# A change to a kernel

A Trainium2 kernel in Tile. Each change is traced through the code before it is run; then its result is given, and at the end why.

## The inputs

From the reference program:

~~~python
D_MODEL = 1024
BATCH = 1
SEQ = 256
DEPTH = 2
GRID_W = 64
ROPE_THETA = 10000.0
Q_BLOCK = 128
EPS = 1e-6
GQA_HEADS = 8
GQA_KV_HEADS = 2
GQA_GROUP = GQA_HEADS // GQA_KV_HEADS
GQA_HEAD_DIM = D_MODEL // 16
GQA_Q_W = GQA_HEADS * GQA_HEAD_DIM
GQA_KV_W = GQA_KV_HEADS * GQA_HEAD_DIM
MLA_HEADS = 8
MLA_NOPE_DIM = D_MODEL // 16
MLA_ROPE_DIM = D_MODEL // 32
MLA_V_DIM = D_MODEL // 16
MLA_QK_DIM = MLA_NOPE_DIM + MLA_ROPE_DIM
MLA_Q_RANK = (3 * D_MODEL) // 8
MLA_KV_RANK = D_MODEL // 4
MLA_OUT_W = MLA_HEADS * MLA_V_DIM
D_FF = 4 * D_MODEL
SPLIT_SIZES = (GQA_Q_W, GQA_KV_W, GQA_KV_W, MLA_Q_RANK, MLA_KV_RANK, MLA_ROPE_DIM, 2 * D_MODEL)
IN_W = sum(SPLIT_SIZES)
SPLIT_POINTS = [int(v) for v in np.cumsum(SPLIT_SIZES)[:-1]]
CHUNK = 64
RET_HEADS = 4
RET_DK = 64
RET_DV = 64
RET_THETA = 10000.0
DIFF_HEADS = 4
DIFF_DK = 64
DIFF_DV = 2 * DIFF_DK
ROPE_THETA_2 = 500000.0
ROPE_DIMS = DIFF_DK // 4
GLA_HEADS = 4
GLA_DK = 32
GLA_DV = 64
GLA_RANK = 16
N_GROUPS = 8
def setup_inputs(seed=0):
    out = dict(first_inputs(seed))
    for name, value in second_inputs(seed + 1).items():
        if name != "x":
            out[name + "_2"] = value
    return out
def setup_inputs(seed=0):
    import zlib
    import numpy as np
    out = dict(_drawn_inputs(seed))
    spreads = {}
    factors = {'b_mod_2': 2.992,
     'norm1_g_2': 8.0,
     'norm2_g_2': 5.113,
     'ret_norm_g_2': 8.0,
     'diff_q_g_2': 8.0,
     'diff_k_g_2': 8.0,
     'lam_q1_2': 8.0,
     'lam_k1_2': 8.0,
     'lam_q2_2': 8.0,
     'lam_k2_2': 8.0,
     'diff_sub_g_2': 8.0,
     'gla_w_a2_2': 3.653,
     'gla_b_a_2': 8.0,
     'gla_norm_g_2': 8.0,
     'router_b_2': 3.259}
    for name, (base, spread) in spreads.items():
        noise = np.random.default_rng([zlib.crc32(name.encode()), seed]).standard_normal(out[name].shape)
        drawn = base * np.exp(spread * noise) if base else spread * noise
        out[name] = jnp.asarray(drawn.astype(out[name].dtype))
    for name, factor in factors.items():
        out[name] = (out[name] * factor).astype(out[name].dtype)
    return out
~~~

## The kernel

This version passes the check below. Parts that the changes do not touch are left out, as marked.

~~~python
import math
from contextlib import ExitStack
import numpy as np
import concourse.bass as bass
import concourse.tile as tile
from concourse import mybir
from concourse._compat import with_exitstack
F = mybir.dt.float32
R = mybir.dt.float32r
BF = mybir.dt.bfloat16
I32 = mybir.dt.int32
U8 = mybir.dt.uint8
# ... lines 13 to 15 left out
PSUM = bass.MemoryType.PSUM
S, D, DEPTH, DFF = 256, 1024, 2, 4096
EPS = 1e-6
NE, NG, CAP = 32, 8, 64
NBLK = 8
# ... lines 21 to 80 left out
        same = (i[:, None] // blk) == (i[None, :] // blk)
# ... lines 82 to 116 left out
def build(ctx, tc, I, out, cols, cols2, dbg=None):
# ... lines 118 to 122 left out
    wk = ctx.enter_context(tc.tile_pool(name="wk", bufs=1))
# ... lines 124 to 134 left out
        return wk.tile([128, w], dt, name=name, tag="sm%d" % w, bufs=6)
    def t2(shape=(128, 512), dt=F, name="t2"):
        return wk.tile(list(shape), dt, name=name, tag="t2", bufs=NT2)
# ... lines 138 to 143 left out
    tiles, when = {}, {}
# ... lines 145 to 171 left out
    def slot(name, shape, dt=F):
        st["work"] += 1
        assert st["live"] + st["work"] <= NSLOT, (name, st)
        return big.tile(shape, dt, name=name, tag="slot", bufs=NSLOT)
    def free(n=1):
# ... lines 177 to 291 left out
    def load_rows():
        for nm, w in ROWS:
            o = ROFF[nm][0]
            src = I[nm]
            nc.sync.dma_start(rows[:, :, o:o + w], bass.AP(tensor=src.tensor, offset=src.offset, ap=[[0, 128], [w, DEPTH], [1, w]]))
# ... lines 297 to 612 left out
        before = next_norm(norm_steps(x_chunk, None, 8, uh, ul, V(l, "pre_mix_g") if l else put_col(st["first"])), 2 if l else 1)
# ... lines 614 to 895 left out
        before = next_norm(norm_steps(x_chunk, None, 8, uh, ul, V(l, "pre_ffn_g")))
# ... lines 897 to 944 left out
    router = cst.tile([128, 8, NE], F, name="router")
    rbias = cst.tile([128, NE], F, name="rbias")
    wa2 = cst.tile([16, 2, 128], F, name="wa2")
    pos_i = cst.tile([128, 2], I32, name="pos_i")
    def load_second():
        nc.sync.dma_start(router, rows_of(I["router_w_2"]))
        nc.sync.dma_start(g2run, I["norm2_g_2"].rearrange("l (p k) -> p l k", p=128))
        nc.sync.dma_start(rbias, I["router_b_2"][None, :].to_broadcast([128, NE]))
# ... lines 953 to 1017 left out
    def stream_second(l):
# ... lines 1019 to 1025 left out
        for i in range(NE // 2):
            for nm, src, k, n in (("g", I["w_gate_2"], 8, 512), ("u", I["w_up_2"], 8, 512), ("d", I["w_down_2"], 4, 1024)):
                for e in (2 * i, 2 * i + 1):
                    add("e%s%d_%d" % (nm, l, e), (kp if nm == "d" and i == NE // 2 - 1 else rows_of)(src[l, e]), k, n, "turns" if nm in TURNS and i == NE // 2 - 1 else None)
# ... lines 1030 to 1051 left out
    def second_mix(l):
# ... lines 1053 to 1078 left out
        before = next_norm(norm_steps(x_hat(DA[:, :2048].rearrange("p (t e) -> p t e", t=2)), None, 8, hh, hl, a1, ms(0)))
# ... lines 1080 to 1417 left out
        ra = t2((128, 8, NE), name="ra")
        dve.scalar_tensor_tensor(a2, modr[:, l, 1], 1.0, g2run[:, l], op0=OP.add, op1=OP.mult)
        pool.tensor_tensor(ra, router, a2[:, :, None].to_broadcast([128, 8, NE]), op=OP.mult)
# ... lines 1421 to 1436 left out
    def list_past(cnt, pl3, wg3, nblk_i, eid_i, ov):
# ... lines 1438 to 1446 left out
        idx = K("iota1")[:, :NBLK][:, :, None].to_broadcast([128, NBLK, NE])
        o = [t2((128, NBLK, NE), name="o%d" % j) for j in range(3)]
        for j in range(3):
            dve.scalar_tensor_tensor(ss[j], run_, j + 1.0, ss[j], op0=OP.add, op1=OP.mult)
            dve.tensor_tensor(o[j], ss[j][:, None, :].to_broadcast([128, NBLK, NE]), idx, op=OP.is_equal)
        o1, o2 = o[0], t2((128, NBLK, NE), name="ow")
# ... lines 1453 to 1459 left out
        dve.tensor_tensor(o2, o1, K("eidx")[:, None, :].to_broadcast([128, NBLK, NE]), op=OP.mult)
        dve.tensor_reduce(eid, o2, axis=AX.X, op=OP.add)
        dve.tensor_copy(eid_i, eid)
        for t in range(2):
            for j, src in enumerate((pl3, wg3)):
                dve.tensor_tensor(o2, o1, src[:, t][:, None, :].to_broadcast([128, NBLK, NE]), op=OP.mult)
                dve.tensor_reduce(ov[:, j, t], o2, axis=AX.X, op=OP.add)
            dve.tensor_tensor(ov[:, 0, t], ov[:, 0, t], bs, op=OP.subtract)
    def second_moe(l):
# ... lines 1469 to 1488 left out
        for k in range(8):
            mm(p[:, :NE], b2[:, k:k + 1].to_broadcast([128, 128]), router[:, k], k == 0, k == 7)
        rb = small(32, name="rb")
        dve.tensor_copy(rb, p[:, :NE])
# ... lines 1493 to 1519 left out
        dve.scalar_tensor_tensor(bi.rearrange("p (t e) -> p t e", t=2), th.rearrange("p (t e) -> p t e", t=2), 0.5,
                                 rbias[:, None, :].to_broadcast([128, 2, NE]), op0=OP.mult, op1=OP.add)
# ... lines 1522 to 1558 left out
        w3 = lambda a: a.rearrange("p (t e) -> p t e", t=2)
        dve.tensor_reduce(den, w3(wgt), axis=AX.X, op=OP.add)
        dve.reciprocal(rd, den)
        dve.tensor_tensor(w3(wgt), w3(wgt), rd[:, :, None].to_broadcast([128, 2, NE]), op=OP.mult)
        p = bank()
        mm(p[:, 0:64], tri, sel, True)
        mm(p[:, 32:64], ones, sel[:, 0:32], False, True)
        plc, cnt = B64("plc"), small(32, name="cnt")
        dve.scalar_tensor_tensor(plc, p[:, 0:64], 1.0, sel, op0=OP.add, op1=OP.mult)
        p = bank()
        mm(p[:, 0:32], ones, sel[:, 0:32], True)
        mm(p[:, 0:32], ones, sel[:, 32:64], False, True)
        act.activation(cnt, p[:, 0:32], AF.Copy)
        dump("wgt%d" % l, wgt)
        dump("plc%d" % l, plc)
        iota1 = K("iota1")
        pl3, wg3 = w3(plc), w3(wgt)
        nblk_i = wk.tile([128, 1], I32, name="nblk_i", tag="nblk", bufs=1)
        eid_i = wk.tile([128, NBLK], I32, name="eid_i", tag="eidi", bufs=1)
        ov = wk.tile([128, 2, 2, NBLK], F, name="ov", tag="ov", bufs=1)
        def hot(i):
            A = slice(2 * i, 2 * i + 2)
            oh, og = t2((128, 2, 2, 64), name="oh"), t2((128, 2, 2, 64), name="ohg")
            dve.tensor_tensor(oh, iota1[:, :64][:, None, None, :].to_broadcast([128, 2, 2, 64]),
                              pl3[:, :, A][:, :, :, None].to_broadcast([128, 2, 2, 64]), op=OP.is_equal)
            pool.tensor_tensor(og, oh, wg3[:, :, A][:, :, :, None].to_broadcast([128, 2, 2, 64]), op=OP.mult)
            oh, og = [z.rearrange("p t e s -> p t (e s)") for z in (oh, og)]
            return oh, og
        def place(oh, og, between=None):
            hg = []
            for k0 in (0, 4):
                p = bank()
                h_ = quarter("wh").rearrange("p (k s) -> p k s", k=4)
                hg += [h_[:, k] for k in range(4)]
                for k in range(k0, k0 + 4):
                    o = p[:, (k - k0) * 128:(k - k0 + 1) * 128]
                    for t in range(2):
                        mm(o, xr[t][k // 4][:, k % 4], oh[:, t], t == 0, t == 1)
                for k in range(k0, k0 + 4):
                    o = p[:, (k - k0) * 128:(k - k0 + 1) * 128]
                    if k % 2:
                        dve.tensor_scalar(hg[k], o, a2[:, k:k + 1], b2[:, k:k + 1], op0=OP.mult, op1=OP.add)
                    else:
                        act.activation(hg[k], o, AF.Identity, scale=a2[:, k:k + 1], bias=b2[:, k:k + 1])
                if k0 == 0 and between is not None:
                    between()
            p = bank()
            for t in range(2):
                pe.transpose(p[:, t * 128:(t + 1) * 128], oh[:, t], ident)
            for t in range(2):
                mm(p[:, 256:257], og[:, t], ones[:, 0:1], t == 0, t == 1)
            oT, gp = t2((128, 2, 128), R, name="oT"), small(1)
            act.activation(oT, p[:, :256].rearrange("p (t q) -> p t q", t=2), AF.Copy)
            dve.tensor_copy(gp, p[:, 256:257])
            return hg, (oT, gp)
        def evac_y(py, gp, last=False):
            y = [(quarter("wl", R), quarter("wl", R)) for _ in range(2)]
            for h in range(2):
                if last:
                    s = t2(name="yg")
                    dve.scalar_tensor_tensor(s, py[h], gp, g2_[:, h * 512:(h + 1) * 512], op0=OP.mult, op1=OP.mult)
                    to_pair(*y[h], s)
                else:
                    to_pair(*y[h], py[h], gp)
            return y
        acc = []
        def combine(i, oT, y):
            if not acc:
                acc.extend([bank(), bank()] for _ in range(2))
            for h in range(2):
                sl = slice(h * 512, (h + 1) * 512)
                for t in range(2):
                    c = acc[t][h] if i < NE // 2 - 1 else bank()
                    mm(c, oT[:, t], y[h][0], i in (0, NE // 2 - 1))
                    mm(c, oT[:, t], y[h][1], False)
                    if i < NE // 2 - 1:
                        continue
                    dve.tensor_tensor(x[:, t, sl], x[:, t, sl], c, op=OP.add)
                    if l == DEPTH - 1:
                        (act if t else nc.sync).dma_start(out[t * 128:(t + 1) * 128, sl], x[:, t, sl])
# ... lines 1639 to 1645 stand in the diff
                oh, og = t2((128, 2, 64), name="oh"), t2((128, 2, 2, 64), name="ohg")
                for t in range(2):
                    dve.tensor_scalar(oh[:, t], iota1[:, :64], cur[:, 0, t:t + 1], None, op0=OP.is_equal)
                    dve.tensor_scalar(og[:, t], iota1[:, :64][:, None, :].to_broadcast([128, 2, 64]), cur[:, 0, t:t + 1],
                                      cur[:, 1, t:t + 1], op0=OP.is_equal, op1=OP.mult)
                two_i = t2((128, 64), name="two_i")
                dve.tensor_tensor(two_i, ident[:, 0:64], ident[:, 64:128], op=OP.add)
                p = bank()
                hg = t2((128, 8, 64), name="hgp")
                for k in range(8):
                    for t in range(2):
                        mm(p[:, k * 64:(k + 1) * 64], xr[t][k // 4][:, k % 4], oh[:, t], t == 0, t == 1)
                for k in range(8):
                    o = p[:, k * 64:(k + 1) * 64]
                    if k % 2:
                        dve.tensor_scalar(hg[:, k], o, a2[:, k:k + 1], b2[:, k:k + 1], op0=OP.mult, op1=OP.add)
                    else:
                        act.activation(hg[:, k], o, AF.Identity, scale=a2[:, k:k + 1], bias=b2[:, k:k + 1])
                p = bank()
                for t in range(2):
                    pe.transpose(p[:, t * 128:(t + 1) * 128], og[:, t].rearrange("p j s -> p (j s)"), ident)
                oT = t2((128, 2, 128), name="oT")
                act.activation(oT, p[:, :256].rearrange("p (t q) -> p t q", t=2), AF.Copy)
                cnt_ = [0]
                def half(src, j, k, n):
                    b = OV[cnt_[0] % 4 // 2][:, cnt_[0] % 2].rearrange("p (k n) -> p k n", n=n)
                    cnt_[0] += 1
                    w = src[l, bass.ds(e, 1)].rearrange("o (p k) n -> p (o k) n", p=128)
                    nc.sync.dma_start(b, w[:, j * k:(j + 1) * k, :])
                    return b
                pg, pu = bank(), bank()
                for src, o in ((I["w_gate_2"], pg), (I["w_up_2"], pu)):
                    for j in range(2):
                        b = half(src, j, 4, 512)
                        for k in (0, 2):
                            mm(o[0:64], hg[:, j * 4 + k], b[:, k], j == 0 and k == 0, j == 1 and k == 2)
                            mm(o[64:128], hg[:, j * 4 + k + 1], b[:, k + 1], j == 0 and k == 0, j == 1 and k == 2)
                gs_, us_ = t2(name="gs_"), t2(name="us_")
                act.activation(gs_, pg, AF.Copy)
                dve.tensor_copy(us_, pu)
                p = bank()
                for j, a in enumerate((gs_, us_)):
                    for k in range(4):
                        mm(p[:, j * 256 + k * 64:j * 256 + k * 64 + 64], a[:, k::4], two_i, True, True)
                sg, uT = t2((128, 256), name="sg"), t2((128, 4, 64), name="uT")
                act.activation(sg, p[:, :256], AF.Silu)
                dve.tensor_tensor(uT, sg.rearrange("p (k s) -> p k s", k=4), p[:, 256:].rearrange("p (k s) -> p k s", k=4), op=OP.mult)
                py = [bank(), bank()]
                for j in range(2):
                    b = half(I["w_down_2"], j, 2, 1024)
                    for k in range(2):
                        for h in range(2):
                            mm(py[h][h * 64:(h + 1) * 64], uT[:, j * 2 + k], b[:, k, h * 512:(h + 1) * 512], j == 0 and k == 0, j == 1 and k == 1)
                y = quarter("wl")
                act.activation(y[0:64], py[0][0:64], AF.Copy)
                dve.tensor_copy(y[64:128], py[1][64:128])
# ... lines 1702 to 1707 stand in the diff
        pend = None
        for i in range(NE // 2):
            ea, eb = 2 * i, 2 * i + 1
            last = i == NE // 2 - 1
            def two(nm, n, lhs, outs):
                ta, tb_ = tiles["e%s%d_%d" % (nm, l, ea)], tiles["e%s%d_%d" % (nm, l, eb)]
                order = [(k, hf) for k in range(n) for hf in range(len(outs))]
                for k, hf in sorted(order, key=lambda v: v[1]) if last else order:
                    c, o = slice(hf * 512, (hf + 1) * 512), outs[hf]
                    mm(o[0:64], lhs[k][:, 0:64], ta[:, k, c], k == 0, k == n - 1)
                    mm(o[64:128], lhs[k][:, 64:128], tb_[:, k, c], k == 0, k == n - 1)
                done("e%s%d_%d" % (nm, l, ea))
                done("e%s%d_%d" % (nm, l, eb))
            if i == PAST:
                combine(*pend)
                pend = None
                past_places()
            pg, pu = bank(), bank()
            two("g", 8, h2, [pg])
            if i == 0:
                list_past(cnt, pl3, wg3, nblk_i, eid_i, ov)
                g2_ = bcast_row(ms(5))
            sg = t2(name="sg")
            act.activation(sg, pg, AF.Silu)
            if pend is not None:
                combine(*pend)
            if last:
                for t in range(2):
                    for h in range(2):
                        sl = slice(h * 512, (h + 1) * 512)
                        tmp = t2(name="pn")
                        dve.tensor_tensor(tmp, acc[t][h], g2_[:, sl], op=OP.mult)
                        pool.tensor_tensor(x[:, t, sl], x[:, t, sl], tmp, op=OP.add)
            spots = None if last else hot(i + 1)
            two("u", 8, h2, [pu])
            u_, uT = t2(name="u_"), t2((128, 4, 128), name="uT")
            for a in (0, 256) if last else (0,):
                sl = slice(a, a + 256 if last else 512)
                dve.tensor_tensor(u_[:, sl], sg[:, sl], pu[:, sl], op=OP.mult)
            def turn_u(n=1):
                for a in range(0, 4, 4 // n):
                    b = a + 4 // n
                    p = bank()
                    for k in range(a, b):
                        pe.transpose(p[:, k * 128:(k + 1) * 128], u_[:, k * 128:(k + 1) * 128] if last else u_[:, k::4], ident)
                    v = p[:, a * 128:b * 128].rearrange("p (k s) -> p k s", s=128)
                    if a:
                        dve.tensor_copy(uT[:, a:b], v)
                    else:
                        act.activation(uT[:, a:b], v, AF.Copy)
            if last:
                turn_u(2)
                nxt = None, None
            else:
                nxt = place(*spots, turn_u)
            py = [bank(), bank()]
            two("d", 4, [uT[:, k] for k in range(4)], py)
            if i == PAST - 2:
                reserve(2)
            if i == NE // 2 - 2:
                reserve(4)
            pend = (i, oT[0], evac_y(py, oT[1], last))
            h2, oT = nxt
        combine(*pend)
        dump("xo%d" % l, x)
    for l in range(DEPTH):
        stream_first(l)
    for l in range(DEPTH):
        stream_second(l)
    plan()
    st["first"] = load_col(I["pre_mix_g"][0:1, :])
    reserve(5)
    raw = [load_vec(l) for l in range(DEPTH)]
    first_layer(0)
    side.append(tables())
    first_layer(1)
    for _ in side.pop():
        pass
    st["mod"] = 0
    for l in range(DEPTH):
        second_mix(l)
        second_moe(l)
NSLOT = 8
KQ = 2
TK = 4
TURNS = "gud"
WARM = 20
# ... lines 1795 to 1800 stand in the diff
        "w_branch_a", "w_branch_b", "w_o", "w_ffn_up", "w_ffn_down", "pre_mix_g", "post_mix_g", "pre_ffn_g",
        "post_ffn_g", "c_2", "positions_2", "w_mod_2", "b_mod_2", "norm1_g_2", "norm2_g_2", "w_in_2",
        "ret_norm_g_2", "diff_q_g_2", "diff_k_g_2", "lam_q1_2", "lam_k1_2", "lam_q2_2", "lam_k2_2",
        "diff_sub_g_2", "gla_w_a2_2", "gla_b_a_2", "gla_norm_g_2", "w_out_2", "router_w_2", "router_b_2",
        "w_gate_2", "w_up_2", "w_down_2"]
def kernel(**inputs):
    import concourse.bacc as _bacc
    from concourse.bass_utils import run_bass_kernel_spmd as _run
    nc = _bacc.Bacc("TRN2", target_bir_lowering=False, num_devices=1)
    c1, c2, m8, cols, cols2 = constants()
    given = {name: np.ascontiguousarray(inputs[name]) for name in _INS}
    given.update(cst=c1, cst2=c2, m8=m8)
    arrays, aps = {}, {}
    for name, a in given.items():
        arrays["in_" + name] = a
        aps[name] = nc.dram_tensor("in_" + name, a.shape, mybir.dt.from_np(a.dtype), kind="ExternalInput").ap()
    aps["x"] = aps["x"][0]
    out = nc.dram_tensor("out_0", (1, S, D), F, kind="ExternalOutput").ap()
    with tile.TileContext(nc) as tc:
        build(tc, aps, out[0], cols, cols2)
    r = _run(nc, [arrays], core_ids=[0])
    return r.results[0]["out_0"]
~~~

## The check

Each version is built for the chip and then run in the instruction-level simulator with its race detector on. The run must end, and the outputs must be finite and agree with the reference within bounds. A version can fail by a data race, a semaphore race, a deadlock, NaN or inf, wrong values, a read of memory that it has not written, or a refusal by the build. The simulator fills memory that was never written with NaN and refuses most reads of bytes that still belong to an earlier tile. Tile gives a tile its slot at its first write; tiles of one tag take their slots in the order in which the code first writes them, while other ready work may be reordered; a deadlock over slots is found when the kernel is built.

## Change 1, to the kernel above

~~~diff
--- before.py
+++ after.py
@@ -1639,7 +1639,7 @@
         def past_places():
             OV = [slot("OV", [128, 2, 2048]) for _ in range(2)]
             nblk = nc.values_load(nblk_i[0:1, 0:1], min_val=0, max_val=NBLK - 1)
-            with tc.For_i(0, nblk, 1) as iv:
+            def block(iv):
                 e = nc.sync.value_load(eid_i[0:1, bass.ds(iv, 1)], min_val=0, max_val=NE - 1)
                 cur = wk.tile([128, 2, 2], F, name="cur", tag="cur", bufs=1)
                 dve.tensor_copy(cur, ov[:, :, :, bass.ds(iv, 1)].rearrange("p j t o -> p j (t o)"))
@@ -1702,6 +1702,12 @@
                 for h in range(2):
                     for t in range(2):
                         mm(acc[t][h], oT[h * 64:(h + 1) * 64, t], y[h * 64:(h + 1) * 64], False)
+            for j in range(FEW):
+                with tc.If(nblk > j):
+                    block(j)
+            with tc.If(nblk > FEW):
+                with tc.For_i(FEW, nblk, 1) as iv:
+                    block(iv)
             reserve(0)
             free(2)
         h2, oT = place(*hot(0))
@@ -1795,6 +1801,7 @@
 LAG = 1
 MT6 = 9
 PAST = 8
+FEW = 2
 NT2 = 10
 NSPLIT = 4
 _INS = ["x", "w_in", "b_gate", "q_norm_g", "k_norm_g", "q_a_norm_g", "kv_a_norm_g", "w_q_up", "w_kv_up",
~~~

### Trace

1. The diff, hunk by hunk.
- Hunk 1: `with tc.For_i(0, nblk, 1) as iv:` becomes `def block(iv):`. The body is unchanged. It touches `eid_i`, `ov`, tags "cur", "t2" and "slot" (`OV`), `quarter("wl")`, `bank()` and `acc`.
- Hunk 2: `block(0)` under `tc.If(nblk > 0)`, `block(1)` under `tc.If(nblk > 1)`, then `For_i(2, nblk, 1)` nested in `tc.If(nblk > 2)`. The body is traced three times per layer instead of once.
- Hunk 3: `FEW = 2`.

2. Are the same trips run? `nblk` lies in 0..7 (`max_val=NBLK - 1`).
- nblk = 0: all three conditions are false, no trip.
- nblk = 1: block 0. nblk = 2: blocks 0, 1, and `2 > 2` is false.
- nblk = 3: blocks 0, 1, then the loop gives iv = 2.
- nblk = 7: blocks 0, 1, then iv = 2..6.
Each case equals `range(nblk)`, with none repeated or dropped.

3. Indices. `eid_i[0:1, bass.ds(iv, 1)]` and `ov[:, :, :, bass.ds(iv, 1)]` now get the constants 0 and 1, then a register in 2..6. The last dimension has NBLK = 8 columns, so the largest index, 6, is inside. `eid_i` is written whole by `dve.tensor_copy(eid_i, eid)`. `ov[:, j, t]` is written for j, t in 0..1. Both happen in `list_past` at `i == 0`, before `past_places()` at `i == PAST` = 8. The reads find written bytes.

4. Does any block read a tile that only a skippable block writes? Within a call, `cur`, `oh`, `og`, `two_i`, `hg`, `oT`, `gs_`, `us_`, `sg`, `uT` and `y` are each allocated, written and consumed. `two_i` is rebuilt per call from `ident`. After the three constructs only `reserve(0)`, `free(2)` and later users of `acc` remain. A skipped block leaves no unwritten tile for a reader.

5. `OV` is shared by three bodies. `cnt_ = [0]` resets in every call. The six `half` calls give cnt 0..5:
- gate: `OV[0][:,0]`, `OV[0][:,1]`
- up: `OV[1][:,0]`, `OV[1][:,1]`
- down: `4 % 4 // 2 = 0`, so `OV[0][:,0]`, `OV[0][:,1]` again
Each `dma_start(b, ...)` fills 4×512 or 2×1024 = 2048 elements, the whole half, before its matmuls read it. Can block 1's gate load into `OV[0][:,0]` land while block 0's down matmuls still read it? Both go through the same tile handle, so Tile records a write-after-read edge. An `If` body is also scheduled as one unit that does not interleave with instructions outside it. The overwrite is ordered behind those reads.

6. Where do the `OV` tiles get their slots? The first write moves from the loop body into `tc.If(nblk > 0)`. The conditions are nested in value: `nblk > 1` implies `nblk > 0`. A later block therefore never runs without the first. With nblk = 0 nothing touches `OV`. The bodies of `reserve` and `free` are left out; the two `slot` calls and `free(2)` stay outside `block`, so the count is unchanged.

7. Tag "t2" has NT2 = 10 slots. One call takes nine tiles: `oh`, `og`, `two_i`, `hg`, `oT`, `gs_`, `us_`, `sg`, `uT`. Must block 1 hold tiles beside block 0's? Block 0's last t2 readers are the `acc` matmuls on `oT`, inside its own body. All nine are dead when block 1 first writes `oh`. Peak demand stays that of one call. Tag "cur" has `bufs=1`; its readers are the `tensor_scalar` lines early in the call, so the slot is free for the next `tensor_copy`.

8. PSUM. `acc` holds four banks across all bodies, which leaves four of eight. A call takes seven in order: `p`, `p`, `pg`, `pu`, `p`, `py[0]`, `py[1]`. Each is evacuated in the call: into `hg`, `oT`, `gs_`, `us_`, `sg`/`uT`, and `y`. None outlives its body, so tripling the trace adds no live bank. The definition of `bank()` is left out.

9. Accumulation into `acc`. `mm(acc[t][h], oT[h*64:(h+1)*64, t], y[...], False)` never sets the start flag. The Trainium skill, "PSUM — Partial Sum Buffer", states that such a matmul adds where the written bit is set. `combine(0, ...)` started each `acc` bank, and `combine(*pend)` for i = 7 precedes `past_places()`. The start flags inside a block target other banks. The h = 0 and h = 1 matmuls use different row tiles and write different banks, `acc[t][0]` and `acc[t][1]`. The sums arrive in the order 0, 1, 2, …, as before.

10. Registers and control flow. `e = nc.sync.value_load(...)` is made anew in each call and used only by that call's `nc.sync.dma_start`. `nblk` is loaded once outside and read by three comparisons and the loop bound. The Trainium skill does not say whether a dynamic loop inside an `If` or a register start bound of 2 meets a builder limit. The printed lines show no illegal operand.

11. Weighing. No printed line yields a race, a stale read or a changed sum. The riskiest new access is block 1's load into `OV[0][:, 0]` after block 0's down matmuls. It is closed by the write-after-read edge that Tile records on the shared handle from `OV = [slot("OV", ...)]`. The remaining doubt is a build refusal or slot deadlock over tiles spanning conditional bodies. The forecast is a pass.

Verdict before the run: it passes the check (chance of passing: 73 in 100).

### Result

The version passed the check. It also gave the right result on a Trainium2 chip.

## Why change 1 passed

A near version deadlocked:

~~~text
DeadlockException: Deadlock detected!
Tile oh_11378 (needed by I-11366, BassTileConditionalBlock from kernel.py::1707) is waiting for a slot of tag 't2' of pool 'wk' (bufs=10); only 1 of that tag's slots is held (by oT_11308), but this control-flow block can't start until as many are free as its body uses.
If the tiles on a line above must be live at the same time, raise bufs= for their tag or give some of them another tag.
  line 1825, in kernel: with tile.TileContext(nc) as tc:
~~~

From that version to this one:

~~~diff
--- before.py
+++ after.py
@@ -1640,8 +1640,8 @@
             OV = [slot("OV", [128, 2, 2048]) for _ in range(2)]
             nblk = nc.values_load(nblk_i[0:1, 0:1], min_val=0, max_val=NBLK - 1)
-            def block(j_):
-                e = nc.sync.value_load(eid_i[0:1, j_:j_ + 1], min_val=0, max_val=NE - 1)
+            def block(iv):
+                e = nc.sync.value_load(eid_i[0:1, bass.ds(iv, 1)], min_val=0, max_val=NE - 1)
                 cur = wk.tile([128, 2, 2], F, name="cur", tag="cur", bufs=1)
-                dve.tensor_copy(cur, ov[:, :, :, j_:j_ + 1].rearrange("p j t o -> p j (t o)"))
+                dve.tensor_copy(cur, ov[:, :, :, bass.ds(iv, 1)].rearrange("p j t o -> p j (t o)"))
                 oh, og = t2((128, 2, 64), name="oh"), t2((128, 2, 2, 64), name="ohg")
                 for t in range(2):
@@ -1703,10 +1703,10 @@
                     for t in range(2):
                         mm(acc[t][h], oT[h * 64:(h + 1) * 64, t], y[h * 64:(h + 1) * 64], False)
-            def blocks(j_):
-                if j_ < NBLK - 1:
-                    with tc.If(nblk > j_):
-                        block(j_)
-                        blocks(j_ + 1)
-            blocks(0)
+            for j in range(FEW):
+                with tc.If(nblk > j):
+                    block(j)
+            with tc.If(nblk > FEW):
+                with tc.For_i(FEW, nblk, 1) as iv:
+                    block(iv)
             reserve(0)
             free(2)
@@ -1802,4 +1802,5 @@
 MT6 = 9
 PAST = 8
+FEW = 2
 NT2 = 10
 NSPLIT = 4
~~~

The weak place was tag "t2", with `NT2 = 10` slots. The deciding rule comes from the near version's message: a control-flow block "can't start until as many are free as its body uses".

One call of `block` allocates nine t2 tiles: `oh`, `og`, `two_i`, `hg`, `oT`, `gs_`, `us_`, `sg`, `uT`. The message shows one slot held from outside, by `oT_11308`, likely the `oT` of `nxt = place(*spots, turn_u)` at i = 7, which `h2, oT = nxt` keeps live past `past_places()` (`pend` is already combined and set to `None` there). So 9 + 1 = 10, with no slot spare.

The near version calls `blocks(j_ + 1)` inside `with tc.If(nblk > j_):`. The outer body therefore holds all seven blocks, j_ = 0..6, with 63 t2 tiles. Its demand exceeds the nine free slots, `oh_11378` waits, and the build reports the deadlock.

In this version `for j in range(FEW): with tc.If(nblk > j): block(j)` closes each `If` before the next opens. The last `If` holds only a `For_i` with one traced call. Each body asks for nine slots and finds nine. The same outside `oT` is live at `past_places()` in the passing kernel, where the single `For_i` body also held one call. Which values of `nblk` the simulator and chip runs took is not shown.

The trace in hindsight. Step 7 decided it: nine t2 tiles per call and one call per body. It stopped short of the slot held from outside the blocks, so it missed that 9 + 1 = 10 leaves no margin, and it argued from tile lifetimes rather than from the block's entry condition. Step 10 calls the start bound of 2 a register, but `FEW` is a Python constant and only the end bound `nblk` is loaded at run time; nothing rests on this slip. Step 6 rested on the left-out `reserve` and `free`, step 8 on the left-out `bank()`, and step 5 on Tile recording the edge across conditional bodies. The result settles the doubts of steps 10 and 11: the build accepts a `For_i` starting at 2 inside an `If`, and `OV` and `acc` spanning the bodies.

To carry over. When a loop body is peeled or nested into `tc.If` blocks, take each tag with slots held by tiles that are live across the block but not used in it (here "t2", with the outside `oT`): count the tiles of that tag that each outermost block's whole body uses, add those held slots, and compare the sum with `bufs`.
